# A change to a kernel

A Trainium2 kernel in raw Bass. Each change is traced through the code before it is run; then its result is given, and at the end why.

## The inputs

From the reference program:

~~~python
D_MODEL = 1024
BATCH = 1
SEQ = 512
DEPTH = 4
DEC_BATCH = 8
DEC_SEQ = 4
PAST_LEN = 256
PAGE_SIZE = 128
N_MIXERS = 3
N_HG_LAYERS = (DEPTH + 2) // 3
N_AT_LAYERS = (DEPTH + 1) // 3
N_RW_LAYERS = DEPTH // 3
HG_HEADS = 8
HG_DK = 128
HG_DV = D_MODEL // HG_HEADS
HG_FDIM = HG_HEADS * HG_DK
HG_CHUNK = 64
HG_F_MIN = 1e-30
AT_HEADS = 8
AT_HD = D_MODEL // AT_HEADS // 2
AT_QBLK = 128
SUBLN_EPS = 1e-5
RW_HEAD = 64
RW_HEADS = D_MODEL // RW_HEAD
RW_DECAY_LORA = 64
RW_AAA_LORA = 64
RW_GATE_LORA = 128
RW_GN_EPS = 64e-5
D_FF = 256 * ((8 * D_MODEL + 3 * 256 - 1) // (3 * 256))
RMS_EPS = 1e-6
kernel_name = 'hybrid_hgrn2_diffattn_rwkv7_decode_step'
~~~

The reference program's inputs, by name, type and shape:

~~~text
x_prompt: float32 [1, 512, 1024]
x_sample: float32 [8, 4, 1024]
cache_k: float32 [1, 20, 128, 8, 128]
cache_v: float32 [1, 20, 128, 8, 128]
page_table: int32 [8, 2]
state_hgrn: float32 [2, 8, 8, 128, 128]
state_rwkv: float32 [1, 8, 16, 64, 64]
state_shift: float32 [1, 8, 1024]
norm_mix: float32 [4, 1024]
norm_ffn: float32 [4, 1024]
final_norm: float32 [1024]
ffn_w_in: float32 [4, 1024, 5632]
ffn_w_out: float32 [4, 2816, 1024]
hg_w_in: float32 [2, 1024, 4096]
hg_lb_raw: float32 [4, 1024]
hg_norm: float32 [2, 1024]
hg_w_out: float32 [2, 1024, 1024]
at_w_in: float32 [1, 1024, 3072]
at_lam: float32 [1, 4, 64]
at_subln: float32 [1, 128]
at_w_out: float32 [1, 1024, 1024]
rw_mix: float32 [1, 6, 1024]
rw_w_rkv: float32 [1, 3, 1024, 1024]
rw_w0: float32 [1, 1024]
rw_w1: float32 [1, 1024, 64]
rw_w2: float32 [1, 64, 1024]
rw_a0: float32 [1, 1024]
rw_a1: float32 [1, 1024, 64]
rw_a2: float32 [1, 64, 1024]
rw_g1: float32 [1, 1024, 128]
rw_g2: float32 [1, 128, 1024]
rw_k_k: float32 [1, 1024]
rw_k_a: float32 [1, 1024]
rw_r_k: float32 [1, 16, 64]
rw_ln_w: float32 [1, 1024]
rw_ln_b: float32 [1, 1024]
rw_w_o: float32 [1, 1024, 1024]
~~~

## The kernel

This version passes the check below. Parts that the changes do not touch are left out, as marked.

~~~python
import math
from contextlib import ExitStack
import numpy as np
import concourse.bass as bass
from concourse import mybir
F32 = mybir.dt.float32
I32 = mybir.dt.int32
F32R = mybir.dt.float32r
ALU = mybir.AluOpType
ACT = mybir.ActivationFunctionType
AX = mybir.AxisListType
D = 1024
P = 128
KC = D // P
# ... lines 15 to 17 left out
NT = NP_TOK + NS_TOK
HALF = NT // 2
# ... lines 20 to 22 left out
FU = FC // 2
HU = 2 * FU + KC
SLOTS = 4
SLOT = FU * P
HEADS = 8
# ... lines 28 to 35 left out
HD = 64
# ... lines 37 to 153 left out
def build(nc, T, depth=DEPTH):
    UB = unit_bases(depth)
    with ExitStack() as ctx:
        def sb(name, shape, dt=F32):
            return ctx.enter_context(nc.sbuf_tensor(name, shape, dt))
        S = Semaphores(nc, ctx)
# ... lines 160 to 164 left out
        ring = sb("ring", [P, SLOTS * SLOT])
# ... lines 166 to 189 left out
        def acc(k):
            return PS[:, 2 * k:2 * k + 2, 0:HALF]
        def halves(ap):
            return ap.rearrange("p (a t) -> p a t", a=2)
# ... lines 194 to 196 left out
        cell = sb("cell", [P, 64])
        ar = Arena(arena_r, SPLIT)
        hh, hl = (ar.take(KC * NT) for _ in range(2))
        wh = [ar.take(SLOT) for _ in range(2)]
        wl = [ar.take(SLOT) for _ in range(2)]
        shared = ar.at
        wh3, wl3 = wh + [ar.take(D)], wl + [ar.take(D)]
# ... lines 204 to 247 left out
        c_nm, c_ls, c_rl = ([cell[:, o + 2 * n:o + 2 * n + 2] for n in range(2)] for o in (20, 24, 28))
        c_ssq, c_std, c_rs = (cell[:, o:o + 6] for o in (36, 42, 48))
        c_snm, c_sls, c_srl, c_sco = (cell[:, o:o + 2] for o in (54, 56, 58, 60))
# ... lines 251 to 257 stand in the diff
        rw_hwa, rw_hg = ar.take(NT), ar.take(NT)
        rw_sh = ar.take(KC * 9)
        rw_ls, rw_lg = ([ar.take(P) for _ in range(2)] for _ in range(2))
        rw_lw = rw_R[:, 4 * NT:4 * NT + KC * 256]
        MW = N2 * C2
        rw_p, rw_bc, rw_kn, rw_pp, rw_rn, rw_k2, rw_be, rw_pi = (
# ... lines 264 to 284 left out
        ar = Arena(ring, (out2 + 2) * SLOT)
        ar.take(out2 * SLOT)
        rw_st0, rw_st = ([ar.take(N2 * HD) for _ in range(2)] for _ in range(2))
# ... lines 288 to 296 stand in the diff
        SMP_MM = ("y", "xy", "hw", "u", "ut")
# ... lines 298 to 308 left out
        def upto(steps, step, h):
            return h * len(steps) + steps.index(step) + 1
# ... lines 311 to 313 left out
        def of_pair(area, h, t0=0, t1=NT):
            return area[:, h * NT + t0:h * NT + t1]
# ... lines 316 to 340 left out
        def _(sp):
            sp.dma_start(vec[:, :], T["vec"]).then_inc(S("x_in0"), 16)
            sp.dma_start(ring[:, 0:D], T["w_mix0"][0, :, :]).then_inc(S("slot_in0"), 16)
            for c in range(KC):
                cs = slice(c * NT, (c + 1) * NT)
                sp.dma_start(X[:, cs], T["x"][:, cs]).then_inc(S(("x_in0", "x_in1", "x_in2")[(c + 1) // 3]), 16)
                if c == 1:
                    sp.dma_start(ring[:, SLOT:SLOT + D], T["w_mix0"][1, :, :]).then_inc(S("slot_in1"), 16)
# ... lines 349 to 413 left out
            def rwkv_units(layer):
                src, base = T[f"w_mix{layer}"], UB[layer, "mix"]
                for n in range(3 * HEADS):
# ... lines 417 to 419 left out
                    sp.dma_start(ring[:, u % 4 * SLOT:u % 4 * SLOT + D], src[row, :, :]).then_inc(S(f"slot_in{u % 4}"), 16)
# ... lines 421 to 451 left out
        def _(pe):
# ... lines 453 to 489 left out
            def block_product(a, w, c, hi, lo, start, stop):
                ws = slice(c * P, (c + 1) * P)
                for n, (part, rhs) in enumerate(((wh3[w], hi), (wh3[w], lo), (wl3[w], hi))):
                    for hf in range(2):
                        o = c * NT + hf * HALF
                        mm = pe.matmul(PS[:, 2 * a + hf, 0:HALF], part[:, ws], rhs[:, o:o + HALF],
                                       start=start and n == 0, stop=stop and n == 2)
                return mm
# ... lines 498 to 535 left out
            def hgrn(layer):
# ... lines 537 to 539 left out
                def project(h, first, last, head0=False):
                    for n in range(first, last):
                        k, c = n // KC, n % KC
                        if c == 0:
                            pe.wait_ge(S(L + before[k]), h + 1)
                            pe.wait_ge(S(L + "wl"), h * 4 + (KC * j + k + 1))
                        if head0 and k == 0:
                            pe.wait_ge(S(L + "hl"), 2 * KC * j + c + 1)
# ... lines 548 to 625 left out
                def out_block(m, c):
                    if c == 0:
                        pe.wait_ge(S(L + "x"), m + KC * j + 1)
                        pe.wait_ge(S(L + "wl"), 4 * HEADS * (j + 1) + KC * j + m + 1)
                    if m == 0:
                        pe.wait_ge(S(L + "hl"), 2 * KC * j + KC + c + 1)
# ... lines 632 to 833 left out
            def rwkv(layer):
# ... lines 835 to 837 left out
                def unit_block(n, c):
                    k, h = n // HEADS, n % HEADS
                    if c == 0:
                        pe.wait_ge(S("rw_wl"), n + 1)
                        if n >= 2:
                            pe.wait_ge(S("rw_ev"), n - 1)
                    if h == 0 or n == 1:
                        pe.wait_ge(S("rw_hl"), KC * k + c + 1)
# ... lines 846 to 853 left out
                def over_tokens(a, w, src):
                    for hf in range(2):
                        mm = pe.matmul(PS[:, 2 * a + hf, 0:HALF], w, src[:, hf * HALF:(hf + 1) * HALF], start=True, stop=True)
                    return mm
# ... lines 858 to 881 left out
                def hidden_wa():
                    pe.wait_ge(S("rw_xm"), KC + 2)
                    pe.wait_ge(S("rw_lw_in"), 16)
                    for c in range(KC):
                        for hf in range(2):
                            o = c * NT + hf * HALF
                            pe.matmul(PS[0:HD, 4 + hf, 0:HALF], rw_lw[:, c * 256:c * 256 + HD], rw_K[:, o:o + HALF],
                                      start=c == 0, stop=c == KC - 1)
                            mm = pe.matmul(PS[HD:P, 4 + hf, 0:HALF], rw_lw[:, c * 256 + HD:c * 256 + P], rw_V[:, o:o + HALF],
                                           start=c == 0, stop=c == KC - 1)
                    mm.then_inc(S("rw_lora_mm"), 1)
                def hidden_g():
                    pe.wait_ge(S("rw_xm"), KC + 3)
                    for c in range(KC):
                        for hf in range(2):
                            o = c * NT + hf * HALF
                            mm = pe.matmul(PS[:, 6 + hf, 0:HALF], rw_lw[:, c * 256 + P:(c + 1) * 256], rw_K[:, o:o + HALF],
                                           start=c == 0, stop=c == KC - 1)
                    mm.then_inc(S("rw_lora_mm"), 1)
                def key_norm(n, a):
                    pe.wait_ge(S("rw_prep_ev"), upto(PREP_EV, "kn_sq", n))
                    if n:
                        pe.wait_ge(S("rw_masked"), upto(MASKED, "smp", n - 1))
# ... lines 905 to 911 stand in the diff
                    over_tokens(a, rw_ls[n % 2][0:HD, :], rw_hwa[0:HD, :]).then_inc(S("rw_prep_mm"), 1)
                def rate(n, a):
                    pe.wait_ge(S("rw_prep_ev"), upto(PREP_EV, "w", n))
                    over_tokens(a, rw_ls[n % 2][HD:P, :], rw_hwa[HD:P, :]).then_inc(S("rw_prep_mm"), 1)
                def bonus(n, a):
# ... lines 917 to 919 left out
                    over_tokens(a, blocks, of_pair(rw_K, n)).then_inc(S("rw_prep_mm"), 1)
                def matrix(n, k):
                    s = n % 2
                    if k == 0:
                        pe.wait_ge(S("rw_prep"), upto(PREP, "ops", n))
                        pe.wait_ge(S("rw_prep_ev"), upto(PREP_EV, "a", n))
                        if n >= 2:
                            pe.wait_ge(S("rw_gn_ev"), upto(GN_EV, "rt", n - 2))
# ... lines 928 to 931 left out
                    pairs = ((rw_be[s], rw_pp[s]), (rw_pp[s], rw_be[s]), (rw_k2[s], rw_pp[s]),
                             (rw_be[s], of_pair(rw_R, n)), (rw_k2[s], of_pair(rw_R, n)))
# ... lines 934 to 962 left out
                def sample_inverse(h):
                    s = h % 2
                    pe.wait_ge(S("rw_s_inv"), 2 * h + 1)
                    if h:
                        pe.wait_ge(S("rw_state"), h)
# ... lines 968 to 1014 left out
                def sample_state(h):
                    s = h % 2
                    pe.wait_ge(S("rw_vx"), h + 1)
                    pe.wait_ge(S("rw_st"), N2 * (h + 1))
                    pe.wait_ge(S("rw_op_ev"), h + 1)
                    for hd in rw_heads:
                        mm = pe.matmul(PS[hd, 5, :], rw_tms[s][hd, 2 * HD:3 * HD], rw_vx[s][hd, :], start=True, stop=True)
                    mm.then_inc(S("rw_dss_mm"), 1)
                def mean(g):
                    pe.wait_ge(S("rw_o_ev"), g + 1)
                    if g < HEADS - 1:
                        pe.wait_ge(S("rw_tm_ev"), upto(TM, "tms", g + 1))
# ... lines 1027 to 1039 stand in the diff
                    r = of_pair(rw_R, h)
                    def level(lv, *more_products):
# ... lines 1042 to 1049 left out
                    def level_2(lv):
# ... lines 1051 to 1053 left out
                        elif h:
                            pe.wait_ge(S("rw_o_ev"), h)
# ... lines 1056 to 1065 left out
                    if more:
                        key_norm(n, 0)
# ... lines 1068 to 1101 left out
                    if former:
# ... lines 1103 to 1127 left out
                    sample_turn(h)
                    pe.wait_ge(S("rw_st"), N2 * (h + 1))
# ... lines 1130 to 1155 stand in the diff
                    unit_block(0, c)
                    if c:
# ... lines 1158 to 1166 left out
                for step, a, n in ((key_norm, 2, 17), (decay, 3, 18), (rate, 2, 19), (bonus, 3, 20)):
# ... lines 1168 to 1171 left out
                pe.wait_ge(S("rw_ev"), 3 * HEADS)
                for k in range(6):
# ... lines 1174 to 1179 stand in the diff
                        out_block(m, c)
                out_block(0, KC - 1)
# ... lines 1182 to 1190 left out
        def _(act):
# ... lines 1192 to 1195 left out
            def root(name, a):
                act.wait_ge(S("norm_ssq"), nth(name) + 1)
                act.activation(halves(rstd[:, :]), acc(a), ACT.Sqrt, scale=1.0 / D, bias=scratch[:, 0:1])\
                   .then_inc(S("norm_rms"), 1)
            def folded_root(name):
                act.wait_ge(S("norm_ssq"), nth(name) + 1)
                act.activation(rstd[:, 0:NT // 4], PS[:, 0, 0:NT // 4], ACT.Sqrt, scale=1024.0 / D, bias=scratch[:, 1:2])\
                   .then_inc(S("norm_rms"), 1)
            def high(L, gain, src, dst, c):
                act.activation(dst[:, c * NT:(c + 1) * NT], src[:, c, :], ACT.Copy, scale=vec3[:, gain, c:c + 1])\
                   .then_inc(S(L + "hh"), 1)
            def done(ubase, i, k):
                act.wait_ge(S("unit_done"), i * 4 + (ubase + k + 1))
            def hg_split(layer, h, n):
# ... lines 1210 to 1212 left out
                act.activation(wh[n % 2][:, 0:D], ring[:, k * SLOT:k * SLOT + D], ACT.Copy).then_inc(S("hg_wh"), 1)
            def at_split(layer, h, n):
                u = UB[layer, "mix"] + n
                act.wait_ge(S(f"slot_in{u % 4}"), h * 16 + 16 * (u // 4 + 1))
                act.activation(wh3[n][:, 0:D], ring[:, u % 4 * SLOT:u % 4 * SLOT + D], ACT.Copy).then_inc(S("at_wh"), 1)
            def rw_split(layer, n):
                u = UB[layer, "mix"] + n
                act.wait_ge(S(f"slot_in{u % 4}"), 16 * (u // 4 + 1))
                act.activation(wh[n % 2][:, 0:D], ring[:, u % 4 * SLOT:u % 4 * SLOT + D], ACT.Copy).then_inc(S("rw_wh"), 1)
# ... lines 1222 to 1341 left out
            def attention(layer):
# ... lines 1343 to 1347 left out
                def out_split(m):
                    u = UB[layer, "out"] + m
                    act.wait_ge(S(f"slot_in{u % 4}"), 16 * (u // 4 + 1))
                    act.wait_ge(S(f"last_in{u % 4}"), 16 * (m // 4 + 1))
                    act.activation(wh[m % 2][:, 0:D], ring[:, u % 4 * SLOT:u % 4 * SLOT + D], ACT.Copy).then_inc(S("at_wh"), 1)
                def out_high(c):
                    act.activation(hh[:, c * NT:(c + 1) * NT], o3[:, c, :], ACT.Copy).then_inc(S("at_hh"), 1)
                def mix(h, more):
# ... lines 1356 to 1414 left out
                    act.activation(c_std, c_ssq, ACT.Sqrt, scale=1.0 / P, bias=c_sub).then_inc(S("at_std"), 1)
# ... lines 1416 to 1426 left out
                for m in range(KC):
                    act.wait_ge(S("unit_done"), UB[layer, "out"] + m + 1)
                    if m < KC - 2:
                        out_split(m + 2)
# ... lines 1431 to 1434 left out
            def rwkv(layer):
# ... lines 1436 to 1438 left out
                def high_part(src, c):
                    act.activation(hh[:, c * NT:(c + 1) * NT], of_pair(src, c), ACT.Copy).then_inc(S("rw_hh"), 1)
                def unit(n):
# ... lines 1442 to 1446 left out
                    act.activation(halves(of_pair((rw_R, rw_K, rw_V)[n // HEADS], n % HEADS)), acc(n % 2), ACT.Copy)\
                       .then_inc(S("rw_ev"), 1)
                def key_square(n):
                    act.wait_ge(S("rw_prep"), upto(PREP, "kn", n))
# ... lines 1451 to 1459 stand in the diff
                        act.wait_ge(S("rw_state"), n - 1)
                    act.activation(halves(rw_p[n % 2]), acc(a), ACT.Sigmoid, bias=vec3[:, V_W0, n:n + 1]).then_inc(S("rw_prep_ev"), 1)
                def rate(n, a):
                    act.wait_ge(S("rw_prep_mm"), upto(PREP_MM, "a", n))
                    act.activation(halves(rw_be[n % 2]), acc(a), ACT.Sigmoid, bias=vec3[:, V_A0, n:n + 1]).then_inc(S("rw_prep_ev"), 1)
                def exps(n):
                    s = n % 2
                    act.wait_ge(S("rw_prep"), upto(PREP, "bc", n))
                    act.activation(rw_p[s], rw_bc[s], ACT.Exp, scale=-KAPPA)
                    act.activation(rw_pi[s], rw_bc[s], ACT.Exp, scale=KAPPA)
                    act.activation(rw_pp[s], rw_pp[s], ACT.Exp, scale=-KAPPA).then_inc(S("rw_prep_ev"), 1)
# ... lines 1471 to 1494 left out
                def sample_hw(h):
# ... lines 1496 to 1499 left out
                    act.activation(both_sides(rw_wr[h % 2], 1), by_sample(of_pair(rw_R, h, NP_TOK, NT)), ACT.Copy)
# ... lines 1501 to 1509 left out
                def centre_square(g):
                    act.wait_ge(S("rw_oc"), g + 1)
                    act.wait_ge(S("rw_yb"), g)
# ... lines 1513 to 1522 stand in the diff
                    def state(c):
# ... lines 1524 to 1529 left out
                        key_square(n)
# ... lines 1531 to 1538 stand in the diff
                    if more:
                        decay(n, 0)
# ... lines 1541 to 1547 left out
                    if more:
                        exps(n)
                    act.wait_ge(S("rw_y_mm"), INV * h + INV)
                    act.activation(rw_hv[s], PS[:, 6, :], ACT.Copy)
                    if former:
                        gates(g)
                    level(h, 5)
                    if former:
                        centre_square(g)
                    act.wait_ge(S("rw_post_mm"), 2 * h + 1)
# ... lines 1558 to 1565 stand in the diff
                    for c in range(1, 5):
                        state(c)
# ... lines 1568 to 1575 left out
                    act.activation(in_order(of_pair(rw_R, h, 0, NP_TOK)), two_banks(4, 1), ACT.Copy).then_inc(S("rw_op_ev"), 1)
                    act.wait_ge(S("rw_o_mm"), h + 1)
                    act.activation(by_sample(of_pair(rw_R, h, NP_TOK, NT)), both_sides(PS[:, 7, 0:2 * NS_TOK], 1), ACT.Copy).then_inc(S("rw_o_ev"), 1)
                def out_split(m):
# ... lines 1580 to 1586 stand in the diff
                unit(0)
                unit(1)
# ... lines 1589 to 1591 left out
                act.activation(halves(rw_hwa[0:HD, :]), PS[0:HD, 4:6, 0:HALF], ACT.Tanh).then_inc(S("rw_hidden"), 1)
                act.activation(halves(rw_hwa[HD:P, :]), PS[HD:P, 4:6, 0:HALF], ACT.Copy).then_inc(S("rw_hidden"), 1)
                unit(4)
                act.activation(halves(rw_hg), acc(3), ACT.Sigmoid).then_inc(S("rw_hidden"), 1)
                for n in range(5, 2 * HEADS + 1):
                    if n % HEADS == HEADS - 1:
                        act.wait_ge(S("rw_xm"), KC + 3 + n // HEADS + 1)
                        for c in range(KC):
# ... lines 1600 to 1602 left out
                                act.wait_ge(S("unit_done"), base + n + 1)
                            high_part(rw_V, c)
# ... lines 1605 to 1611 stand in the diff
                rate(0, 2)
                exps(0)
                for n in range(20, 3 * HEADS):
                    unit(n)
                matrix(0)
# ... lines 1617 to 1641 stand in the diff
            for c in range(KC):
                if c < 2:
# ... lines 1644 to 1646 left out
                high("hg_", V_MIX, x3, hh, c)
# ... lines 1648 to 1655 left out
        def _(dve):
            def factor(name):
                dve.wait_ge(S("norm_rms"), nth(name) + 1)
                dve.reciprocal(rstd[:, :], rstd[:, :])
                dve.drain()
            def folded_factor(name):
                dve.wait_ge(S("norm_rms"), nth(name) + 1)
                dve.reciprocal(rstd[:, 0:NT // 4], rstd[:, 0:NT // 4]).then_inc(S("fin_r"), 1)
# ... lines 1664 to 1672 left out
            def low(L, count, gain, src, hi, lo, c):
                cs = slice(c * NT, (c + 1) * NT)
                dve.wait_ge(S(L + "hh"), count + c + 1)
                dve.scalar_tensor_tensor(lo[:, cs], src[:, c, :], vec3[:, gain, c:c + 1], hi[:, cs].bitcast(F32),
                                         ALU.mult, ALU.subtract).then_inc(S(L + "hl"), 1)
            def hg_rest(layer, h, n):
                k = (UB[layer, "mix"] + n) % 4
                dve.wait_ge(S("hg_wh"), h * 4 + (KC * (layer // 3) + n + 1))
                dve.tensor_tensor(wl[n % 2][:, 0:D], ring[:, k * SLOT:k * SLOT + D],
                                  wh[n % 2][:, 0:D].bitcast(F32), ALU.subtract).then_inc(S("hg_wl"), 1)
            def at_rest(layer, h, n):
                u = UB[layer, "mix"] + n
                dve.wait_ge(S("at_wh"), h * 3 + (n + 1))
                dve.tensor_tensor(wl3[n][:, 0:D], ring[:, u % 4 * SLOT:u % 4 * SLOT + D],
                                  wh3[n][:, 0:D].bitcast(F32), ALU.subtract).then_inc(S("at_wl"), 1)
            def rw_rest(layer, n):
                u = UB[layer, "mix"] + n
                dve.wait_ge(S("rw_wh"), n + 1)
                dve.tensor_tensor(wl[n % 2][:, 0:D], ring[:, u % 4 * SLOT:u % 4 * SLOT + D],
                                  wh[n % 2][:, 0:D].bitcast(F32), ALU.subtract).then_inc(S("rw_wl"), 1)
            def ff_rest(layer, i, n, width):
                k = (UB[layer, "ff"] + n) % 4
                dve.wait_ge(S("ff_wh"), i * 4 + (2 * HU * layer + n + 1))
                dve.tensor_tensor(wl[n % 2][:, 0:width], ring[:, k * SLOT:k * SLOT + width],
                                  wh[n % 2][:, 0:width].bitcast(F32), ALU.subtract).then_inc(S("ff_wl"), 1)
# ... lines 1698 to 1717 left out
            def feed_forward(layer):
                base = UB[layer, "ff"]
                for s in range(2):
# ... lines 1721 to 1751 left out
                    for m in range(KC):
                        dve.wait_ge(S("unit_done"), base + n0 + m + 1)
                        xm = halves(X[:, m * NT:(m + 1) * NT])
                        dve.tensor_tensor(xm, xm, acc(2 + m % 2), ALU.add).then_inc(S("ff_x"), 1)
# ... lines 1756 to 1759 left out
            def hgrn(layer):
# ... lines 1761 to 1786 left out
                def mix(h, more):
# ... lines 1788 to 1805 left out
                    for n in range(LEVELS):
# ... lines 1807 to 1810 left out
                        else:
# ... lines 1812 to 1825 left out
                            dve.tensor_tensor(kv[:, :, 0, :], kv[:, :, 0, :],
                                              dv[:, :, 1:2].to_broadcast([P, m, blk]), ALU.mult).then_inc(S(L + "lvl"), 1)
# ... lines 1828 to 1902 left out
            def add_rows(L, h, base, d, accs, layer=None):
                if layer is not None:
                    ff_rest(layer, 0, 0, D)
                for m in range(KC):
# ... lines 1907 to 1911 left out
                    dve.tensor_tensor(xm, xm, acc(accs[m % len(accs)]), ALU.add).then_inc(S(L + "x"), 1)
# ... lines 1913 to 1919 left out
            def attention(layer):
# ... lines 1921 to 1938 left out
                def key_evict(h, first=False):
# ... lines 1940 to 1942 left out
                    dve.tensor_tensor(halves(at_k), acc(1), halves(rstd[:, :]), ALU.mult).then_inc(S("at_ev_k"), 1)
# ... lines 1944 to 1952 left out
                def mix(h, more):
# ... lines 1954 to 1973 left out
                    def out_rest(m):
                        u = UB[layer, "out"] + m
                        dve.wait_ge(S("at_wh"), 3 * HEADS + m + 1)
                        dve.tensor_tensor(wl[m % 2][:, 0:D], ring[:, u % 4 * SLOT:u % 4 * SLOT + D],
                                          wh[m % 2][:, 0:D].bitcast(F32), ALU.subtract).then_inc(S("at_wl"), 1)
                    def out_low(c):
                        cs = slice(c * NT, (c + 1) * NT)
                        dve.wait_ge(S("at_hh"), KC + c + 1)
                        dve.tensor_tensor(hl[:, cs], O[:, cs], hh[:, cs].bitcast(F32), ALU.subtract).then_inc(S("at_hl"), 1)
# ... lines 1983 to 1994 left out
                    dve.tensor_tensor(halves(at_v), acc(0), halves(rstd[:, :]), ALU.mult).then_inc(S("at_ev_v"), 1)
# ... lines 1996 to 2038 left out
                    else:
                        out_low(KC - 1)
                        for m in range(KC):
# ... lines 2042 to 2047 left out
                            dve.tensor_tensor(xm, xm, acc(m % 4), ALU.add).then_inc(S("at_x"), 1)
# ... lines 2049 to 2058 left out
            def rwkv(layer):
# ... lines 2060 to 2064 left out
                def every(mask):
                    return mask.unsqueeze(1).to_broadcast([P, N2, C2])
# ... lines 2067 to 2071 left out
                def mixed(mix, dst, c):
                    return dve.scalar_tensor_tensor(of_pair(dst, c), o3[:, c, :], vec3[:, V_RWMIX + mix, c:c + 1], h3[:, c, :],
                                                    ALU.mult, ALU.add)
                def low_part(src, k, c):
                    cs = slice(c * NT, (c + 1) * NT)
                    dve.wait_ge(S("rw_hh"), KC * k + c + 1)
# ... lines 2078 to 2090 stand in the diff
                    dve.tensor_tensor_scan(rw_bc[s], const("reset"), rw_p[s], 0.0, ALU.mult, ALU.add)
                    dve.drain()
                    dve.tensor_tensor(rw_pp[s], rw_bc[s], rw_p[s], ALU.subtract).then_inc(S("rw_prep"), 1)
                def rates(n):
                    s = n % 2
# ... lines 2096 to 2101 stand in the diff
                    dve.tensor_tensor(rw_be[s], rw_be[s], rw_kn[s], ALU.mult)
                    dve.drain()
                    dve.scalar_tensor_tensor(k, of_pair(rw_R, n), gain(V_RK, n), rw_k2[s], ALU.mult, ALU.mult)\
                       .then_inc(S("rw_prep"), 1)
                def operands(n):
                    s = n % 2
                    r = of_pair(rw_R, n)
                    dve.drain()
                    dve.wait_ge(S("rw_prep_ev"), upto(PREP_EV, "exps", n))
# ... lines 2111 to 2114 left out
                def bonus(n, a):
                    dve.wait_ge(S("rw_prep_mm"), upto(PREP_MM, "bonus", n))
                    dve.tensor_tensor(halves(of_pair(rw_K, n)), acc(a), halves(of_pair(rw_V, n)), ALU.mult).then_inc(S("rw_prep"), 1)
# ... lines 2118 to 2120 left out
                def ends(n):
# ... lines 2122 to 2124 left out
                    for dst, src in ((rw_bc[s], rw_k2[s]), (rw_kn[s], rw_be[s])):
                        dve.tensor_tensor(chunks(dst[:, 0:NP_TOK], N2, C2), chunks(src[:, 0:NP_TOK], N2, C2),
                                          pc.to_broadcast([P, N2, C2]), ALU.mult)
                        last = dve.tensor_tensor(chunks(dst[:, NP_TOK:NT], NB, TB), chunks(src[:, NP_TOK:NT], NB, TB),
                                                 pcs.to_broadcast([P, NB, TB]), ALU.mult)
# ... lines 2130 to 2175 left out
                def spread(dst, src):
                    return dve.tensor_tensor(dst.rearrange("p (b v) -> p b v", b=NB), src.unsqueeze(1).to_broadcast([P, NB, HD]),
                                             const("bmask2").unsqueeze(2).to_broadcast([P, NB, HD]), ALU.mult)
                def sample_state(h):
                    s = h % 2
                    st3 = rw_st0[s].rearrange("p (b v) -> p b v", b=NB)
                    dve.wait_ge(S("rw_dss_mm"), h + 1)
                    dve.tensor_tensor(st3, st3, chunk_ends(h)[1].to_broadcast([P, NB, HD]), ALU.mult)
                    dve.drain()
                    dve.tensor_tensor(rw_st0[s], rw_st0[s], PS[:, 5, :], ALU.add).then_inc(S("rw_state"), 1)
                def centred(g):
                    o = halves(of_pair(rw_R, g))
                    dve.wait_ge(S("rw_gn_mm"), upto(GN_MM, "mu", g))
# ... lines 2189 to 2204 stand in the diff
                    more, former = n < HEADS, g >= 0
                    if more:
# ... lines 2207 to 2210 left out
                    sample_masked(h)
# ... lines 2212 to 2225 stand in the diff
                        decays(n)
                    if former:
# ... lines 2228 to 2232 left out
                    dve.tensor_tensor(mat(rw_at[s]), eye, pc.to_broadcast([P, N2, C2]), ALU.mult)
# ... lines 2234 to 2238 left out
                    r = in_order(of_pair(rw_R, h, 0, NP_TOK))
# ... lines 2240 to 2242 left out
                    if former:
                        normed(g)
# ... lines 2245 to 2248 left out
                    elif former:
                        gated(g)
                    dve.wait_ge(S("rw_smp_ev"), upto(SMP_EV, "ut", h))
                    spread(rw_vx[s], rw_tms[s][:, 0:HD]).then_inc(S("rw_vx"), 1)
# ... lines 2253 to 2260 stand in the diff
                def normed_input(c):
# ... lines 2262 to 2264 left out
                for c in range(KC):
# ... lines 2266 to 2268 left out
                    dve.tensor_tensor(o3[:, c, 1:NP_TOK], h3[:, c, 0:NP_TOK - 1], h3[:, c, 1:NP_TOK], ALU.subtract)
# ... lines 2270 to 2272 left out
                    dve.tensor_tensor(os_[:, :, 1:TB], hs[:, :, 0:TB - 1], hs[:, :, 1:TB], ALU.subtract)
                    dve.tensor_tensor(os_[:, :, 0], vec3[:, V_SHIFT:V_SHIFT + NB, c], hs[:, :, 0], ALU.subtract)
                    if c:
                        low_part(rw_K, 0, c - 1)
                    dve.drain()
                    mixed(0, rw_K, c).then_inc(S("rw_xm"), 1)
                low_part(rw_K, 0, KC - 1)
# ... lines 2280 to 2290 left out
                mix_all(4, rw_V)
# ... lines 2292 to 2295 left out
                mix_all(1, rw_V)
# ... lines 2297 to 2300 left out
                for c in range(KC):
                    low_part(rw_V, 1, c)
                rw_rest(layer, 9)
                mix_all(2, rw_V)
# ... lines 2305 to 2307 left out
                for c in range(KC):
                    low_part(rw_V, 2, c)
# ... lines 2310 to 2317 stand in the diff
                rates(0)
# ... lines 2319 to 2331 left out
                masked(0, "rbt", rw_zkt, 2, 0, "strict")
# ... lines 2333 to 2352 stand in the diff
                    dve.tensor_tensor(xm, xm, acc((0, 3, 1, 2)[m % 4]), ALU.add).then_inc(S("rw_x"), 1)
                    after_mixer(layer, m)
                dve.wait_ge(S("rw_sh_out"), 16)
            def lower_bounds():
# ... lines 2357 to 2363 left out
                dve.tensor_tensor(lbs[:, :].rearrange("p (l c) -> p l c", l=4), raw.rearrange("p (l c) -> p l c", l=4),
                                  mx.unsqueeze(1).to_broadcast([P, 4, KC]), ALU.subtract).then_inc(S("col_dve"), 1)
# ... lines 2366 to 2371 left out
                dve.reciprocal(rs, sm)
                dve.drain()
                dve.tensor_tensor(lbs[:, :].rearrange("p (l c) -> p l c", l=4), lbs[:, :].rearrange("p (l c) -> p l c", l=4),
                                  rs.unsqueeze(1).to_broadcast([P, 4, KC]), ALU.mult)
# ... lines 2376 to 2400 left out
        def _(pool):
# ... lines 2402 to 2444 left out
            def rwkv(layer):
# ... lines 2446 to 2451 left out
                def gate_weights(h):
                    pool.dma_start(rw_lg[h % 2], T["rw_g2"][h, :, :]).then_inc(S(f"rw_lg_in{h % 2}"), 16)
                def states(h):
                    pool.dma_start(rw_st0[h % 2], T["rw_s0"][h, :, :]).then_inc(S(f"rw_s0_in{h % 2}"), 16)
                for h in range(2):
                    hidden_weights(h)
# ... lines 2458 to 2470 stand in the diff
                    pool.wait_ge(S("rw_st_out"), 32 * (h + 1))
                    pool.sem_inc(S("rw_st_free"), 1)
# ... lines 2473 to 2480 stand in the diff
                    pool.wait_ge(S("ff_x"), 2 * KC * layer + CREDITS["ff_x"])
# ... lines 2482 to 2566 left out
~~~

## The check

Each version is built for the chip and then run in the instruction-level simulator with its race detector on. The run must end, and the outputs must be finite and agree with the reference within bounds. A version can fail by a data race, a semaphore race, a deadlock, NaN or inf, wrong values, a read of memory that it has not written, or a refusal by the build. The simulator fills memory that was never written with NaN and refuses most reads of bytes that still belong to an earlier tile.

## Change 1, to the kernel above

~~~diff
--- before.py
+++ after.py
@@ -251,7 +251,7 @@
         c_slope, c_gain, c_sign, c_nlam = cell[:, 10:11], cell[:, 11:12], cell[:, 12:13], cell[:, 13:14]
         c_w0a0, c_w0, c_a0 = cell[:, 32:34], cell[:, 32:33], cell[:, 33:34]
         c_lam, c_sub, c_gn = cell[:, 14:18], cell[:, 18:19], cell[:, 19:20]
-        c_table = cell[:, 62:63]
+        c_table, c_half = cell[:, 62:63], cell[:, 63:64]
         ar = Arena(arena_t, ARENA)
         ar.take(shared)
         rw_R, rw_K, rw_V = (ar.take(KC * NT) for _ in range(3))
@@ -288,9 +288,11 @@
         rw_sq = ar.take(NT)
         PREP = ("kn", "bc", "rk", "ops", "bonus", "ends")
         PREP_MM = ("kn", "w", "a", "bonus")
-        PREP_EV = ("kn_sq", "kn_rt", "w", "a", "exps")
-        GN_MM = ("mu", "var")
-        GN_EV = ("sq", "rt")
+        PREP_EV = ("kn_sq", "w", "a", "exps")
+        KEY_POW = [1, 2] + [2 * n - 1 for n in range(2, HEADS)]
+        NORM_POW = [2 * g + 4 for g in range(HEADS - 2)] + [2 * HEADS - 1, 2 * HEADS]
+        GN_MM = ("mu", "g", "var")
+        GN_EV = ("g", "sq", "rt")
         MAT = ("mt", "m", "zkt", "rbt", "rkt", "smp")
         MASKED = ("x", "zkt", "rbt", "rkt", "smp")
         TM = ("v", "z", "kp", "bp", "tms")
@@ -905,7 +907,7 @@
                     over_tokens(a, blocks, rw_rn[n % 2]).then_inc(S("rw_prep_mm"), 1)
                 def decay(n, a):
                     if n:
-                        pe.wait_ge(S("rw_prep_ev"), upto(PREP_EV, "kn_rt", n))
+                        pe.wait_ge(S("rw_kn_ev"), n + 1)
                     else:
                         pe.wait_ge(S("rw_hidden"), 3)
                     pe.wait_ge(S(f"rw_ls_in{n % 2}"), 32 * (n // 2 + 1))
@@ -1027,13 +1029,12 @@
                     over_tokens(1, blocks, of_pair(rw_R, g)).then_inc(S("rw_gn_mm"), 1)
                 def variance(g, a):
                     pe.wait_ge(S("rw_gn_ev"), upto(GN_EV, "sq", g))
-                    pe.wait_ge(S("rw_g_ev"), g + 1)
                     over_tokens(a, blocks, rw_sq).then_inc(S("rw_gn_mm"), 1)
                 def gates(g):
                     if g + 2 < HEADS:
                         pe.wait_ge(S("rw_prep_ev"), upto(PREP_EV, "a", g + 2))
                     pe.wait_ge(S(f"rw_lg_in{g % 2}"), 16 * (g // 2 + 1))
-                    over_tokens(0, rw_lg[g % 2], rw_hg).then_inc(S("rw_g_mm"), 1)
+                    over_tokens(0, rw_lg[g % 2], rw_hg).then_inc(S("rw_gn_mm"), 1)
                 def pair(h):
                     s, n, g = h % 2, h + 1, h - 1
                     more, former = n < HEADS, g >= 0
@@ -1130,26 +1131,21 @@
                     prompt_out(N2 - 1).then_inc(S("rw_op_mm"), 1)
                     if more:
                         matrix(n, 4)
-                    else:
-                        pe.wait_ge(S("rw_gn_ev"), upto(GN_EV, "rt", g))
-                        gates(h)
                     sample_out(h)
                     if more:
                         matrix(n, 5)
-                    else:
-                        mean(h)
                     sample_state(h)
                 def out_block(m, c):
                     if c == 0:
                         if m < 4:
-                            pe.wait_ge(S(("rw_g_ev", "rw_o_ev", "rw_gn_ev", "rw_state")[m]),
-                                       (HEADS, HEADS, upto(GN_EV, "rt", HEADS - 1), HEADS)[m])
+                            pe.wait_ge(S(("rw_gn_ev", "rw_o_ev", "rw_gn_ev", "rw_state")[m]),
+                                       (upto(GN_EV, "g", HEADS - 1), HEADS, upto(GN_EV, "rt", HEADS - 1), HEADS)[m])
                         else:
                             pe.wait_ge(S("rw_x"), m + 1)
                         pe.wait_ge(S("rw_wl"), 3 * HEADS + m + 1)
                     if m < 2:
                         pe.wait_ge(S("rw_hl"), 3 * KC + c + 1)
-                    mm = block_product((0, 3, 1, 2)[m % 4], m % 3, c, hh, hl, c == 0, c == KC - 1)
+                    mm = block_product((0, 3, 1, 2)[m % 4], m % 2, c, hh, hl, c == 0, c == KC - 1)
                     if c == KC - 1:
                         mm.then_inc(S("unit_done"), 1)
                 for c in range(KC):
@@ -1174,6 +1170,8 @@
                     matrix(0, k)
                 for h in range(HEADS):
                     pair(h)
+                mean(HEADS - 1)
+                gates(HEADS - 1)
                 variance(HEADS - 1, 1)
                 for m in range(2):
                     for c in range(KC - 1):
@@ -1451,9 +1449,6 @@
                     if n >= 2:
                         act.wait_ge(S("rw_dss_mm"), n - 1)
                     act.activation(rw_rn[n % 2], rw_kn[n % 2], ACT.Square).then_inc(S("rw_prep_ev"), 1)
-                def key_root(n, a):
-                    act.wait_ge(S("rw_prep_mm"), upto(PREP_MM, "kn", n))
-                    act.activation(halves(rw_rn[n % 2]), acc(a), ACT.Sqrt).then_inc(S("rw_prep_ev"), 1)
                 def decay(n, a):
                     act.wait_ge(S("rw_prep_mm"), upto(PREP_MM, "w", n))
                     if n >= 2:
@@ -1513,10 +1508,10 @@
                     act.activation(rw_sq, of_pair(rw_R, g), ACT.Square).then_inc(S("rw_gn_ev"), 1)
                 def variance_root(g, a):
                     act.wait_ge(S("rw_gn_mm"), upto(GN_MM, "var", g))
-                    act.activation(halves(rw_sq), acc(a), ACT.Sqrt, scale=1.0 / HD, bias=c_gn).then_inc(S("rw_gn_ev"), 1)
+                    act.activation(halves(rw_sq), acc(a), ACT.Identity, scale=1.0 / HD, bias=c_gn).then_inc(S("rw_gn_ev"), 1)
                 def gates(g):
-                    act.wait_ge(S("rw_g_mm"), g + 1)
-                    act.activation(halves(of_pair(rw_V, g)), acc(0), ACT.Copy).then_inc(S("rw_g_ev"), 1)
+                    act.wait_ge(S("rw_gn_mm"), upto(GN_MM, "g", g))
+                    act.activation(halves(of_pair(rw_V, g)), acc(0), ACT.Copy).then_inc(S("rw_gn_ev"), 1)
                 def pair(h):
                     s, n, g = h % 2, h + 1, h - 1
                     more, former = n < HEADS, g >= 0
@@ -1531,8 +1526,6 @@
                     turned(h, 0)
                     turned(h, 1)
                     level(h, 1)
-                    if more:
-                        key_root(n, 0)
                     turned(h, 2)
                     turned(h, 3)
                     level(h, 2)
@@ -1558,8 +1551,6 @@
                     act.activation(rw_nu, PS[:, 6, :], ACT.Copy).then_inc(S("rw_post_ev"), 1)
                     act.wait_ge(S("rw_post_mm"), 2 * h + 2)
                     act.activation(rw_w[s], PS[:, 7, :], ACT.Copy).then_inc(S("rw_post_ev"), 1)
-                    if former:
-                        act.activation(c_table, c_gn, ACT.Sqrt)
                     state(0)
                     if former:
                         variance_root(g, 0)
@@ -1580,7 +1571,7 @@
                     u = UB[layer, "out"] + m
                     act.wait_ge(S(f"slot_in{u % 4}"), 16 * (u // 4 + 1))
                     act.wait_ge(S(f"last_in{u % 4}"), 16 * ((LAYER_RW - LAYER_AT) * (KC // 4) + m // 4 + 1))
-                    act.activation(wh3[m % 3][:, 0:D], ring[:, u % 4 * SLOT:u % 4 * SLOT + D], ACT.Copy).then_inc(S("rw_wh"), 1)
+                    act.activation(wh[m % 2][:, 0:D], ring[:, u % 4 * SLOT:u % 4 * SLOT + D], ACT.Copy).then_inc(S("rw_wh"), 1)
                 for c in range(KC):
                     act.wait_ge(S("rw_xm"), c + 1)
                     high_part(rw_K, c)
@@ -1605,7 +1596,6 @@
                     unit(n)
                 key_square(0)
                 unit(17)
-                key_root(0, 2)
                 unit(18)
                 decay(0, 3)
                 unit(19)
@@ -1617,25 +1607,23 @@
                 for h in range(HEADS):
                     pair(h)
                 last = HEADS - 1
-                gates(last)
-                centre_square(last)
                 act.wait_ge(S("rw_dss_mm"), HEADS)
                 out_split(0)
                 high_part(rw_R, 0)
+                gates(last)
+                centre_square(last)
                 high_part(rw_R, 1)
                 variance_root(last, 1)
                 for c in range(2, KC - 1):
                     high_part(rw_R, c)
                 out_split(1)
-                act.wait_ge(S("rw_hl"), 3 * KC + 4)
-                out_split(2)
                 act.wait_ge(S("rw_yb"), HEADS)
                 high_part(rw_R, KC - 1)
                 for m in range(KC):
                     act.wait_ge(S("unit_done"), UB[layer, "out"] + m + 1)
-                    if m < KC - 3:
-                        out_split(m + 3)
-                    elif m >= KC - 2:
+                    if m < KC - 2:
+                        out_split(m + 2)
+                    else:
                         ff_split(layer, 0, m - (KC - 2), D)
                     after_mixer(layer, m)
                     square(norm_name(layer, "f"), x3, m)
@@ -2078,13 +2066,9 @@
                     dve.tensor_tensor(hl[:, cs], of_pair(src, c), hh[:, cs].bitcast(F32), ALU.subtract).then_inc(S("rw_hl"), 1)
                 def keys(n):
                     dve.tensor_scalar(rw_kn[n % 2], of_pair(rw_K, n), gain(V_KK, n), None, ALU.mult).then_inc(S("rw_prep"), 1)
-                def key_norm(n, hf):
-                    rn = rw_rn[n % 2][:, hf * HALF:(hf + 1) * HALF]
-                    if hf == 0:
-                        dve.wait_ge(S("rw_prep_ev"), upto(PREP_EV, "kn_rt", n))
-                        dve.tensor_scalar(rw_rn[n % 2], rw_rn[n % 2], 1e-12, None, ALU.max)
-                        dve.drain()
-                    dve.reciprocal(rn, rn)
+                def key_norm(n, a):
+                    dve.wait_ge(S("rw_prep_mm"), upto(PREP_MM, "kn", n))
+                    dve.tensor_scalar(halves(rw_rn[n % 2]), acc(a), 1e-24, None, ALU.max).then_inc(S("rw_kn_ev"), 1)
                 def decays(n):
                     s = n % 2
                     dve.wait_ge(S("rw_prep_ev"), upto(PREP_EV, "w", n))
@@ -2096,6 +2080,7 @@
                     k = of_pair(rw_K, n)
                     dve.wait_ge(S("rw_prep_ev"), upto(PREP_EV, "a", n))
                     dve.tensor_scalar(rw_k2[s], rw_be[s], -1.0, gain(V_KA, n), ALU.add, ALU.mult)
+                    dve.wait_ge(S("rw_pow"), KEY_POW[n])
                     dve.tensor_tensor(rw_kn[s], rw_kn[s], rw_rn[s], ALU.mult)
                     dve.drain()
                     dve.scalar_tensor_tensor(rw_k2[s], rw_k2[s], 1.0, k, ALU.add, ALU.mult)
@@ -2189,16 +2174,14 @@
                     dve.scalar_tensor_tensor(o, acc(1), -1.0 / HD, o, ALU.mult, ALU.add).then_inc(S("rw_oc"), 1)
                 def normed(g):
                     o = of_pair(rw_R, g)
-                    dve.wait_ge(S("rw_gn_ev"), upto(GN_EV, "rt", g))
-                    dve.reciprocal(rw_sq, rw_sq)
-                    dve.drain()
+                    dve.wait_ge(S("rw_pow"), NORM_POW[g])
                     dve.scalar_tensor_tensor(o, o, gain(V_LNW, g), rw_sq, ALU.mult, ALU.mult)
                 def gated(g):
                     o = of_pair(rw_R, g)
                     dve.drain()
                     dve.scalar_tensor_tensor(o, o, gain(V_LNB, g), of_pair(rw_K, g), ALU.add, ALU.add)
                     dve.drain()
-                    dve.wait_ge(S("rw_g_ev"), g + 1)
+                    dve.wait_ge(S("rw_gn_ev"), upto(GN_EV, "g", g))
                     dve.tensor_tensor(o, o, of_pair(rw_V, g), ALU.mult).then_inc(S("rw_yb"), 1)
                 def pair(h):
                     s, n, g = h % 2, h + 1, h - 1
@@ -2212,14 +2195,12 @@
                     if former:
                         sample_state(g)
                     level(h, 2)
+                    if more:
+                        key_norm(n, 0)
                     sample_first_level(h)
-                    if more:
-                        key_norm(n, 0)
                     level(h, 3)
                     if g >= 1:
                         gated(g - 1)
-                    if more:
-                        key_norm(n, 1)
                     sample_second_level(h)
                     level(h, 4)
                     if more:
@@ -2253,8 +2234,8 @@
                 def out_rest(m):
                     u = UB[layer, "out"] + m
                     dve.wait_ge(S("rw_wh"), 3 * HEADS + m + 1)
-                    dve.tensor_tensor(wl3[m % 3][:, 0:D], ring[:, u % 4 * SLOT:u % 4 * SLOT + D],
-                                      wh3[m % 3][:, 0:D].bitcast(F32), ALU.subtract).then_inc(S("rw_wl"), 1)
+                    dve.tensor_tensor(wl[m % 2][:, 0:D], ring[:, u % 4 * SLOT:u % 4 * SLOT + D],
+                                      wh[m % 2][:, 0:D].bitcast(F32), ALU.subtract).then_inc(S("rw_wl"), 1)
                 dve.memset(c_gn, GN_EPS)
                 folded_factor(norm_name(layer, "m"))
                 rw_rest(layer, 1)
@@ -2310,8 +2291,7 @@
                 rw_rest(layer, 17)
                 keys(0)
                 rw_rest(layer, 18)
-                key_norm(0, 0)
-                key_norm(0, 1)
+                key_norm(0, 2)
                 rw_rest(layer, 19)
                 decays(0)
                 rw_rest(layer, 20)
@@ -2333,20 +2313,21 @@
                 for h in range(HEADS):
                     pair(h)
                 last = HEADS - 1
+                sample_state(last)
                 centred(last)
-                sample_state(last)
                 out_rest(0)
-                for c in range(KC - 1):
+                for c in range(2):
+                    low_part(rw_R, 3, c)
+                normed(last)
+                gated(last)
+                for c in range(2, KC - 1):
                     low_part(rw_R, 3, c)
                 out_rest(1)
-                normed(last)
-                gated(last)
                 low_part(rw_R, 3, KC - 1)
-                out_rest(2)
                 for m in range(KC):
-                    if m < KC - 3:
-                        out_rest(m + 3)
-                    elif m >= KC - 2:
+                    if m < KC - 2:
+                        out_rest(m + 2)
+                    else:
                         ff_rest(layer, 0, m - (KC - 2), D)
                     dve.wait_ge(S("unit_done"), UB[layer, "out"] + m + 1)
                     xm = halves(X[:, m * NT:(m + 1) * NT])
@@ -2458,13 +2439,27 @@
                     gate_weights(h)
                 pool.wait_ge(S("rw_shift"), 1)
                 pool.dma_start(T["sh_out"], rw_sh).then_inc(S("rw_sh_out"), 16)
+                pool.memset(c_half, -0.5)
+                pool.drain()
+                pool.wait_ge(S("rw_kn_ev"), 1)
+                pool.tensor_tensor(rw_rn[0], rw_rn[0], c_half.to_broadcast([P, NT]), ALU.pow).then_inc(S("rw_pow"), 1)
                 pool.wait_ge(S("unit_done"), base + 3 * HEADS)
                 for h in range(2):
                     states(h)
+                def key_power(n):
+                    pool.wait_ge(S("rw_kn_ev"), n + 1)
+                    pool.tensor_tensor(rw_rn[n % 2], rw_rn[n % 2], c_half.to_broadcast([P, NT]), ALU.pow).then_inc(S("rw_pow"), 1)
+                def norm_power(g):
+                    pool.wait_ge(S("rw_gn_ev"), upto(GN_EV, "rt", g))
+                    pool.tensor_tensor(rw_sq, rw_sq, c_half.to_broadcast([P, NT]), ALU.pow).then_inc(S("rw_pow"), 1)
                 for h in range(HEADS):
                     if h + 2 < HEADS:
                         pool.wait_ge(S("rw_prep_mm"), upto(PREP_MM, "a", h))
                         hidden_weights(h + 2)
+                    if h + 1 < HEADS:
+                        key_power(h + 1)
+                    if h:
+                        norm_power(h - 1)
                     pool.wait_ge(S("rw_state"), h + 1)
                     pool.dma_start(T["rw_so"][h, :, :], rw_st0[h % 2]).then_inc(S("rw_st_out"), 16)
                     pool.dma_start(T["rw_po"][h, :, :], rw_st[h % 2][:, (N2 - 1) * HD:N2 * HD]).then_inc(S("rw_st_out"), 16)
@@ -2473,8 +2468,9 @@
                     if h + 2 < HEADS:
                         states(h + 2)
                     if 1 <= h < HEADS - 1:
-                        pool.wait_ge(S("rw_g_mm"), h)
+                        pool.wait_ge(S("rw_gn_mm"), upto(GN_MM, "g", h - 1))
                         gate_weights(h + 1)
+                norm_power(HEADS - 1)
                 pool.wait_ge(S("rw_sh_out"), 16)
             for layer in range(depth):
                 if layer == 1:
~~~

### Trace

1. Hunks in diff order.
 - `c_half` = cell column 63.
 - `PREP_EV` loses kn_rt. `GN_MM` becomes mu, g, var and `GN_EV` becomes g, sq, rt. `KEY_POW` and `NORM_POW` are new.
 - PE `decay` waits `rw_kn_ev`. `variance` loses its `rw_g_ev` wait. `gates` counts on `rw_gn_mm`.
 - The last pair's `gates(h)` and `mean(h)` move behind `pair`. `out_block` uses buffer `m % 2`.
 - ACT: `key_root` goes, `variance_root` becomes Identity, and `gates` counts on `rw_gn_ev`. The table preload goes, `out_split` uses `wh[m % 2]`, and the tail is reordered.
 - DVE: `key_norm` reads `acc(a)` and writes `rw_rn`. `rates` and `normed` wait `rw_pow`, the reciprocals go, and the tail is reordered.
 - Pool: memset of `c_half`, `key_power`, `norm_power`, and a new gate wait.

2. Do the power tables match Pool's order? Pool runs key 0 (1). h=0: key 1 (2). h=1: key 2 (3), norm 0 (4). h=2: key 3 (5), norm 1 (6). h=6: key 7 (13), norm 5 (14). h=7: norm 6 (15). After the loop: norm 7 (16). `KEY_POW` is 1,2,3,5,7,9,11,13 and `NORM_POW` is 4,6,8,10,12,14,15,16. Every entry agrees.

3. Are the Pool operands legal? `rw_rn`, `rw_sq` and `c_half` are all in SBUF, so the ban on GpSimd touching PSUM is respected. Column 63 is inside `cell` [P, 64], and the printed names stop at 62. The memset is followed by `pool.drain()`, and every core reads only its own partitions. The Trainium skill does not say whether `pow` is accepted there; nothing printed refuses it.

4. Do the values hold? max(ssq, 1e-24)^-0.5 equals 1/max(sqrt(ssq), 1e-12). Identity gives var/64 + eps, and its power -0.5 is the former reciprocal root. Both bases are positive, so no NaN arises.

5. `rw_rn` in the steady state, n = 3. ACT squares, PE sums into acc(0), and DVE waits `rw_prep_mm` for kn and overwrites `rw_rn[1]` after PE's read. Pool waits `rw_kn_ev` 4, and DVE `rates(3)` waits `rw_pow` 5. PE's `decay(3)` rewrites acc(0) only after `rw_kn_ev` 4. ACT's later `key_square(5)` waits for prep kn of 5, issued by DVE after `rates(3)`. The chain closes.

6. The prologue differs: `key_norm(0, 2)` reads acc(2) on DVE, and PE's `rate(0, 2)` rewrites acc(2). `decay(0)` waits `rw_hidden` and `rw_ls_in0`, and `rate` waits prep_ev "w", which is ACT's. Formerly ACT's root preceded that. What now orders DVE's read? DVE issues `rw_rest 18`, `key_norm(0, 2)`, `rw_rest 19`. If unit 19 precedes `rate` on PE, its `pe.wait_ge(S("rw_wl"), n + 1)` = 20 covers the read. The loop `((key_norm, 2, 17), (decay, 3, 18), (rate, 2, 19), ...)` has its body left out. ACT evicts unit 19 and then runs `rate(0, 2)`, as it evicts 18 and then runs `decay(0, 3)`, which fits unit first and step second. With that order the read is covered; the printed lines do not prove it.

7. Removed drain in `normed`: `o` was written by `centred` on DVE, and the Trainium skill warns that same-engine read-after-write needs a semaphore. `rw_pow` follows rt, which follows var, which follows sq, which follows `act.wait_ge(S("rw_oc"), g + 1)`. So the write is complete. In `rates`, the `rw_kn` read is likewise behind kn, kn_sq, the norm product and the power.

8. `rw_sq`: ACT writes squares, PE reads, ACT writes variance after gn_mm var, Pool powers it after rt, and DVE reads it after `rw_pow`. The next `centre_square(g)` waits `rw_yb` g, which is behind `normed(g-1)`. Ordered.

9. `variance` without the `rw_g_ev` wait: both use acc(0) inside a pair. ACT runs `gates(g)` before `centre_square(g)`, so sq at 3g+2 implies the gate eviction at 3g+1. For g = 7 PE runs mean, gates, variance (22, 23, 24) and ACT runs g, sq, rt, which match. In middle pairs PE's mean-before-gates order is left out, and nothing printed contradicts it.

10. The moved `gates(7)` lost its wait for rt of 6, whose read was of acc(0). `mean(7)` first waits `rw_o_ev` 8, incremented on ACT after `variance_root(6, 0)`, and ACT is strict FIFO. The bank is free.

11. ACT's tail now writes `wh[0]` and `hh` before `centre_square(7)`. It waits `rw_dss_mm` 8, which itself waited `rw_vx` 8, near the end of DVE's pair. PE work still to come reads `rw_R`, `blocks`, `rw_lg`, `rw_hg` and `rw_sq`. `rw_R`, `rw_lg` and `rw_hg` are taken after `ar.take(shared)`, and `rw_sq` is in `ring`, so they are clear of `wh` and `hh`. `high_part(rw_R, 0)` and `(rw_R, 1)` need yb 2, long met.

12. Could the tail deadlock? PE mean 7 → DVE `centred` → ACT sq → PE variance → ACT rt → Pool norm 7 → DVE `normed`, `gated` → yb 8 → last `high_part` → `low_part` → `out_block(0, 7)`. DVE needs hh of 0 and 1 before `normed`; ACT issues 0 before `centre_square` and 1 before `variance_root`. `out_rest(1)` needs `out_split(1)`, issued before ACT's yb 8 wait. Pool reaches norm 7 after `rw_state` 8, given by `sample_state(last)`. No cycle.

13. Steady-state cycle? Pool's h−1 turn needs `rw_state` h, which DVE gives before level 2 of pair h, ahead of `key_norm(h+1)`. Its norm_power(h−2) is from an earlier pair. PE's `decay` against DVE's level 2 depends on lines left out. ACT consumes `decay` after its level 2, so the positions agree.

14. Two-buffer output: `out_split(m + 2)` waits `unit_done` of m, then `out_rest(m + 2)` waits `rw_wh`. m = 6 uses buffer 0, m = 7 buffer 1, and the ff units 0 and 1 follow those completions. The removed `rw_hl` wait belonged to buffer 2, now unused. `out_block(0)` waits g of 7 for acc(0), and `out_block(2)` waits rt of 7 for acc(1).

15. Gate weights: h = 1 waits g of 0, count 2, before loading slot 0, which `gates(0)` read. At h = 6 slot 1 waits g of 5. Correct.

16. Weighing: counts, drains and the tail close. The riskiest new access is DVE's read of acc(2) in `key_norm(0, 2)` beside `rate(0, 2)`, closed by unit 19's `rw_wl` wait if the hidden body puts the unit first. A bank race there is the alternative. The forecast is a pass.

Verdict before the run: it passes the check (chance of passing: 75 in 100).

### Result

The version passed the check. It also gave the right result on a Trainium2 chip.

## Why change 1 passed

A near version failed with a semaphore race:

~~~text
SemaphoreRace: Activation (I-18515) increments semaphore 183:rw_prep_ev from 2 to 3 and is not ordered after Pool (I-24045)'s wait for it >= 2, which can be met by DVE (I-21710) (incremented it to 2) and also by this update: on hardware the wait may pass after either.
~~~

From that version to this one:

~~~diff
--- before.py
+++ after.py
@@ -289,5 +289,5 @@
         PREP = ("kn", "bc", "rk", "ops", "bonus", "ends")
         PREP_MM = ("kn", "w", "a", "bonus")
-        PREP_EV = ("kn_sq", "kn_rt", "w", "a", "exps")
+        PREP_EV = ("kn_sq", "w", "a", "exps")
         KEY_POW = [1, 2] + [2 * n - 1 for n in range(2, HEADS)]
         NORM_POW = [2 * g + 4 for g in range(HEADS - 2)] + [2 * HEADS - 1, 2 * HEADS]
@@ -908,5 +908,5 @@
                 def decay(n, a):
                     if n:
-                        pe.wait_ge(S("rw_prep_ev"), upto(PREP_EV, "kn_rt", n))
+                        pe.wait_ge(S("rw_kn_ev"), n + 1)
                     else:
                         pe.wait_ge(S("rw_hidden"), 3)
@@ -2069,5 +2069,5 @@
                 def key_norm(n, a):
                     dve.wait_ge(S("rw_prep_mm"), upto(PREP_MM, "kn", n))
-                    dve.tensor_scalar(halves(rw_rn[n % 2]), acc(a), 1e-24, None, ALU.max).then_inc(S("rw_prep_ev"), 1)
+                    dve.tensor_scalar(halves(rw_rn[n % 2]), acc(a), 1e-24, None, ALU.max).then_inc(S("rw_kn_ev"), 1)
                 def decays(n):
                     s = n % 2
@@ -2442,5 +2442,5 @@
                 pool.memset(c_half, -0.5)
                 pool.drain()
-                pool.wait_ge(S("rw_prep_ev"), upto(PREP_EV, "kn_rt", 0))
+                pool.wait_ge(S("rw_kn_ev"), 1)
                 pool.tensor_tensor(rw_rn[0], rw_rn[0], c_half.to_broadcast([P, NT]), ALU.pow).then_inc(S("rw_pow"), 1)
                 pool.wait_ge(S("unit_done"), base + 3 * HEADS)
@@ -2448,5 +2448,5 @@
                     states(h)
                 def key_power(n):
-                    pool.wait_ge(S("rw_prep_ev"), upto(PREP_EV, "kn_rt", n))
+                    pool.wait_ge(S("rw_kn_ev"), n + 1)
                     pool.tensor_tensor(rw_rn[n % 2], rw_rn[n % 2], c_half.to_broadcast([P, NT]), ALU.pow).then_inc(S("rw_pow"), 1)
                 def norm_power(g):
~~~

The easiest place to break was the count that says the clamped key norm is ready. In the passing version DVE's `key_norm` ends with `.then_inc(S("rw_kn_ev"), 1)`, and the printed lines show no other increment of that semaphore. Pool waits `rw_kn_ev` at 1 for pair 0 and `n + 1` in `key_power`. `PREP_EV` keeps four steps, `kn_sq`, `w`, `a` and `exps`, all printed as ACT increments.

The near version let DVE raise `rw_prep_ev` between ACT's steps. `upto(PREP_EV, "kn_rt", 0)` was 2: ACT's `kn_sq` gives 1, DVE gives 2, and ACT's `w` gives 3, likely the update from 2 to 3 in the message. ACT's `decay(0, 3)` waits for PE's `w` product, and PE's `decay` for n = 0 waits `rw_hidden` and `rw_ls_in0`, not the DVE clamp. ACT's increment could therefore meet Pool's wait for 2 before the clamp had been written, and Pool could raise unclamped bytes to the power. That early passage is not run; the checker reported only that it was possible.

The deciding rule comes from the message: an increment that can also meet a wait that did not count it must be ordered after that wait, or after the increments that the wait counted. The new waits on `rw_gn_mm` and `rw_gn_ev` keep it too, since the printed increments are PE's alone and ACT's alone.

The trace in hindsight. Steps 2, 5, 9 and 15 recount correctly: `KEY_POW[3]` is 5, `NORM_POW` ends in 15 and 16, and the last mu, g and var are 22, 23 and 24. They count values but never ask whether one engine alone raises each semaphore, which is what the near version broke. Step 16 ranked the acc(2) read highest instead. Steps 6, 9 and 13 rested partly on left-out lines. The simulator pass found no race in those places. The build and the right result on the chip settle step 3's doubt whether Pool accepts `pow` here.

To carry over. When a step moves to another engine, check that no semaphore counted in steps is now raised by two engines, unless each later increment is ordered, for every wait it could meet, after that wait or after the increments that the wait counted; here a separate semaphore for DVE's step kept the Pool wait exact.
